# A change to a kernel

A Trainium2 kernel in Tile for eight cores. Each change is traced through the code before it is run; then its result is given, and at the end why.

## The inputs

From the reference program:

~~~python
D_MODEL = 1024
BATCH = 1
SEQ = 256
DEPTH = 2
D_FF = 2816
CHUNK = 128
A_GROUPS = 4
A_GROUP_CH = 128
A_HALF = A_GROUPS * A_GROUP_CH
N_HEADS = 8
HEAD_DIM = 64
ATT_W = N_HEADS * HEAD_DIM
IDX_HEADS = 8
IDX_DIM = 64
TOPK_MAX = 256
Q_BLOCK = 128
ROPE_THETA = 10000.0
EPS = 1e-6
SPLIT_SIZES = (A_HALF, A_HALF, ATT_W, ATT_W, ATT_W, IDX_HEADS * IDX_DIM, IDX_DIM, IDX_HEADS, D_MODEL, D_MODEL)
SPLIT_POINTS = tuple(int(v) for v in np.cumsum(SPLIT_SIZES)[:-1])
N_IN = int(sum(SPLIT_SIZES))
kernel_name = "hybrid_gmlp_dsa_macaron"
_drawn_inputs = setup_float32
def setup_float32(seed: int = 0) -> dict:
    key = jax.random.key(0)
    ks = jax.random.split(key, 20)
    f32 = jnp.float32
    def nrm(k, shape, scale):
        return jax.random.normal(k, shape, f32) * scale
    def gain(k, shape):
        return 1.0 + 0.05 * jax.random.normal(k, shape, f32)
    return {
        "x": jax.random.normal(ks[0], (BATCH, SEQ, D_MODEL), f32),
        "ffn1_norm": gain(ks[1], (DEPTH, D_MODEL)),
        "ffn1_w_gu": nrm(ks[2], (DEPTH, D_MODEL, 2 * D_FF), D_MODEL ** -0.5),
        "ffn1_w_down": nrm(ks[3], (DEPTH, D_FF, D_MODEL), D_FF ** -0.5),
        "mix_norm": gain(ks[4], (DEPTH, D_MODEL)),
        "w_in": nrm(ks[5], (DEPTH, D_MODEL, N_IN), D_MODEL ** -0.5),
        "b_gate": nrm(ks[6], (DEPTH, 2 * D_MODEL), 0.02),
        "gmlp_ln_g": gain(ks[7], (DEPTH, A_HALF)),
        "gmlp_ln_b": nrm(ks[8], (DEPTH, A_HALF), 0.02),
        "gmlp_w_s": nrm(ks[9], (DEPTH, A_GROUPS, CHUNK, CHUNK), 0.5 * CHUNK ** -0.5),
        "gmlp_b_s": 1.0 + 0.1 * jax.random.normal(ks[10], (DEPTH, A_GROUPS, CHUNK), f32),
        "w_pa": nrm(ks[11], (DEPTH, A_HALF, D_MODEL), A_HALF ** -0.5),
        "w_pb": nrm(ks[12], (DEPTH, ATT_W, D_MODEL), ATT_W ** -0.5),
        "w_out": nrm(ks[13], (DEPTH, D_MODEL, D_MODEL), D_MODEL ** -0.5),
        "ffn2_norm": gain(ks[14], (DEPTH, D_MODEL)),
        "ffn2_w_gu": nrm(ks[15], (DEPTH, D_MODEL, 2 * D_FF), D_MODEL ** -0.5),
        "ffn2_w_down": nrm(ks[16], (DEPTH, D_FF, D_MODEL), D_FF ** -0.5),
        "final_norm": gain(ks[17], (D_MODEL,)),
    }
def setup_float32(seed=0):
    import zlib
    import numpy as np
    out = dict(_drawn_inputs(seed))
    spreads = {}
    factors = {'b_gate': 8.0, 'gmlp_ln_g': 5.261, 'gmlp_ln_b': 8.0}
    for name, (base, spread) in spreads.items():
        noise = np.random.default_rng([zlib.crc32(name.encode()), seed]).standard_normal(out[name].shape)
        drawn = base * np.exp(spread * noise) if base else spread * noise
        out[name] = __import__('jax').numpy.asarray(drawn.astype(out[name].dtype))
    for name, factor in factors.items():
        out[name] = (out[name] * factor).astype(out[name].dtype)
    return out
def setup_inputs():
    return {k: jnp.asarray(v).astype(jnp.bfloat16) for k, v in setup_float32(0).items()}
~~~

## The kernel

This version passes the check below.

~~~python
from contextlib import ExitStack
import numpy as np
import ml_dtypes
from concourse import bass, mybir
BF = mybir.dt.bfloat16
F32 = mybir.dt.float32
AF = mybir.ActivationFunctionType
OP = mybir.AluOpType
AX = mybir.AxisListType
ALL = [list(range(8))]
C8 = ("core_a", "core_b", "hbm")
C4 = ("core_a", "core_b")
D, T, L, FF = 1024, 256, 2, 2816
FS = FF // 8
NEG = -1.0e30
SENT = -3.0e38
EPS = 1e-6
ATT = 64 ** -0.5
MT = [(0, 128), (128, 128), (256, 96)]
GC = 0.7978845608028654
GK = 0.044715
def input_shard_spec():
    return {
        "mix_norm": (None, C8),
        "ffn2_norm": (None, C8),
        "final_norm": (C8,),
        "ffn1_w_down": (None, C8, None),
        "ffn2_w_down": (None, C8, None),
        "gmlp_ln_g": (None, C8),
        "gmlp_ln_b": (None, C8),
        "gmlp_w_s": (None, C4, None, None),
        "gmlp_b_s": (None, C4, None),
        "w_pa": (None, None, C8),
        "w_pb": (None, None, C8),
        "w_out": (None, None, C8),
    }
def _tables():
    bf = ml_dtypes.bfloat16
    p = np.arange(128)
    t = np.arange(T, dtype=np.float64)
    inv = 10000.0 ** (-(2.0 * (p % 32)) / 64.0)
    ang = inv[:, None] * t[None, :]
    cos = np.cos(ang)
    sin = np.sin(ang) * np.where((p % 64) < 32, -1.0, 1.0)[:, None]
    ident = np.eye(128)
    sel = np.zeros((128, 2, 8))
    for g in range(2):
        sel[p, g, g * 4 + p // 32] = 1.0
    cf = np.concatenate([cos, sin, ident, sel.reshape(128, 16)], axis=1).astype(np.float32)
    perm = np.zeros((128, 128))
    swap = (p // 64) * 64 + ((p % 64) + 32) % 64
    perm[swap, p] = 1.0
    delta = (p[:, None] % 32 == np.arange(32)[None, :]).astype(np.float64)
    tril = np.tril(np.ones((128, 128)))
    rep = np.zeros((128, 128))
    rep[p % 32, p] = 1.0
    ones = np.tile(np.array([[1.0 / D, 4.0 / D]]), (128, 1))
    cb = np.concatenate([ident, perm, delta, ones, tril, rep], axis=1).astype(bf)
    s = np.arange(T)
    cz = np.zeros((8, 32, T), np.float32)
    for r in range(8):
        tok = np.concatenate([c * 128 + r * 16 + np.arange(16) for c in range(2)])
        cz[r] = np.where(s[None, :] <= tok[:, None], 0.0, NEG)
    return cf, cb, cz
def kernel(tc, ins, outs):
    nc = tc.nc
    PE, DVE, ACT, POOL, SP = nc.tensor, nc.vector, nc.scalar, nc.gpsimd, nc.sync
    cf_np, cb_np, cz_np = _tables()
    cf_d = nc.inline_tensor(cf_np, name="cf_tab")
    cb_d = nc.inline_tensor(cb_np, name="cb_tab")
    cz_d = nc.inline_tensor(cz_np, name="cz_tab")
    out = outs[0]
    pid_sp = SP.partition_id()
    pid_v = DVE.partition_id()
    ET = mybir.EngineType
    with ExitStack() as es:
        P = es.enter_context(tc.sbuf_pool(name="persist", bufs=1))
        WP = es.enter_context(tc.sbuf_pool(name="wts", bufs=2))
        W2 = es.enter_context(tc.sbuf_pool(name="work", bufs=2))
        PS = es.enter_context(tc.psum_pool(name="ps", bufs=2))
        es.enter_context(tc.manual_schedule(engines={ET.PE, ET.DVE, ET.Activation, ET.Pool, ET.SP}))
        def dep(inst, on):
            tc.add_manual_dep(inst.ins, on.ins.name, mybir.DependencyInfo(
                mybir.DependencyClass.Sync, mybir.DependencyReason.DATA), reason="pace")
        queue = []
        def enq(cost, o, i, **kw):
            queue.append((cost, o, i, kw))
        def pump(budget, after=None):
            while queue and budget > 0:
                c, o, i, kw = queue.pop(0)
                q = SP.dma_start(o, i, **kw)
                if after is not None:
                    dep(q, after)
                budget -= c
        wgu, wd, mw = {}, {}, [{} for _ in range(L)]
        def plan_gu(f, l, parts=(0, 1), step=2):
            if (f, l) not in wgu:
                wgu[f, l] = WP.tile([128, 8, 2, FS], BF, name="wgu")
            t = wgu[f, l]
            src = ins[f"ffn{f}_w_gu"][l].rearrange("(k p) (g c) -> p k g c", p=128, g=2)
            for q in parts:
                for kh in range(0, 8, step):
                    enq(.275 * step, t[:, kh:kh + step, q, :], src[:, kh:kh + step, q, bass.ds(pid_sp * FS, FS)])
        def plan_d(f, l):
            t = WP.tile([128, 3, D], BF, name="wd")
            wd[f, l] = t
            src = ins[f"ffn{f}_w_down"][l]
            for j, (o, m) in enumerate(MT):
                enq(0.75, t[0:m, j, :], src[o:o + m, :])
        def w1(l, nm, shape, dt=BF):
            t = WP.tile(shape, dt, name=nm, bufs=1)
            mw[l][nm] = t
            return t
        def plan_qk1(l):
            wi = ins["w_in"][l].rearrange("(k p) n -> p k n", p=128)
            t = w1(l, "qk1", [128, 8, 128])
            enq(.75, t[:, :, 0:64], wi[:, :, bass.ds(pid_sp * 64 + 2560, 64)])
            enq(.75, t[:, :, 64:128], wi[:, :, 3072:3136])
        def plan_mix1(l):
            wi = ins["w_in"][l].rearrange("(k p) n -> p k n", p=128)
            t = w1(l, "wi", [128, 8, 8])
            enq(.45, t[:], wi[:, :, 3136:3144])
            t = w1(l, "vvu", [128, 8, 192])
            enq(.75, t[:, :, 0:64], wi[:, :, bass.ds(pid_sp * 64 + 512, 64)])
            enq(.75, t[:, :, 64:128], wi[:, :, bass.ds(pid_sp * 64, 64)])
            enq(.75, t[:, :, 128:192], wi[:, :, bass.ds(pid_sp * 64 + 2048, 64)])
            t = w1(l, "qk2", [128, 8, 128])
            enq(.75, t[:, :, 0:64], wi[:, :, bass.ds(pid_sp * 64 + 1024, 64)])
            enq(.75, t[:, :, 64:128], wi[:, :, bass.ds(pid_sp * 64 + 1536, 64)])
        def plan_g(l):
            wi = ins["w_in"][l].rearrange("(k p) n -> p k n", p=128)
            t = w1(l, "g", [128, 8, 2, 128])
            for j in range(2):
                for k in range(0, 8, 4):
                    enq(.75, t[:, k:k + 4, j, :], wi[:, k:k + 4, bass.ds(pid_sp * 128 + 3144 + j * 1024, 128)])
        def plan_small(l):
            t = w1(l, "ws", [128, 128])
            enq(.2, t[:], ins["gmlp_w_s"][l, 0])
            t = w1(l, "bs", [128, 1])
            enq(.06, t[:], ins["gmlp_b_s"][l].rearrange("o p -> p o"), allow_slow_non_contiguous=True)
            t = w1(l, "lng", [128, 2, 64])
            enq(.1, t[:, 0, :], ins["gmlp_ln_g"][l:l + 1, :].broadcast_to([128, 64]))
            enq(.1, t[:, 1, :], ins["gmlp_ln_b"][l:l + 1, :].broadcast_to([128, 64]))
            t = w1(l, "bg", [128, 2])
            for j in range(2):
                enq(.06, t[:, j:j + 1], ins["b_gate"][l:l + 1, bass.ds(pid_sp * 128 + j * 1024, 128)].rearrange("o p -> p o"), allow_slow_non_contiguous=True)
        def plan_mix3(l):
            pa = w1(l, "pa", [64, 8, 128])
            pb = w1(l, "pb", [64, 8, 128])
            wo = w1(l, "wo", [128, 8, 128])
            enq(.75, pa[:], ins["w_pa"][l].rearrange("(r p) n -> p r n", p=64))
            enq(.75, pb[:], ins["w_pb"][l].rearrange("(r p) n -> p r n", p=64))
            wos = ins["w_out"][l].rearrange("(r p) n -> p r n", p=128)
            for k in range(0, 8, 4):
                enq(.75, wo[:, k:k + 4], wos[:, k:k + 4])
        xin = P.tile([128, 2, D], BF, name="xin")
        cb = P.tile([128, cb_np.shape[1]], BF, name="cb")
        identb, permb = cb[:, 0:128], cb[:, 128:256]
        delta32, onesb, trilb, repb = cb[:, 256:288], cb[:, 288:290], cb[:, 290:418], cb[:, 418:546]
        g0 = P.tile([8, 128], BF, name="g0")
        SP.dma_start(xin[:, 0, :], ins["x"][0, 0:128, :])
        SP.dma_start(cb[:, 0:128], cb_d[:, 0:128])
        SP.dma_start(g0[:], ins["ffn1_norm"][0].rearrange("(k p) -> k p", p=128))
        SP.dma_start(xin[:, 1, :], ins["x"][0, 128:256, :])
        plan_gu(1, 0)
        pump(99)
        plan_d(1, 0)
        pump(99)
        SP.dma_start(cb[:, 128:546], cb_d[:, 128:546])
        xown = P.tile([128, 2, 128], BF, name="xown")
        SP.dma_start(xown[:], ins["x"][0].rearrange("(c p) f -> p c f", p=128)[:, :, bass.ds(pid_sp * 128, 128)])
        gains = P.tile([128, 7], BF, name="gains")
        for j, nm in ((2, "mix_norm"), (4, "ffn2_norm")):
            SP.dma_start(gains[:, j:j + 2], ins[nm].rearrange("l p -> p l"), allow_slow_non_contiguous=True)
        SP.dma_start(gains[:, 1:2], ins["ffn1_norm"][1:2, bass.ds(pid_sp * 128, 128)].rearrange("l p -> p l"), allow_slow_non_contiguous=True)
        SP.dma_start(gains[:, 6:7], ins["final_norm"].rearrange("(p o) -> p o", o=1), allow_slow_non_contiguous=True)
        cf = P.tile([128, cf_np.shape[1]], F32, name="cf")
        cosT, sinT, identf = cf[:, 0:256], cf[:, 256:512], cf[:, 512:640]
        sel = cf[:, 640:656].rearrange("p (g h) -> p g h", g=2)
        cz = P.tile([32, T], F32, name="cz")
        plan_qk1(0)
        enq(1.0, cf[:], cf_d[:, :])
        enq(.2, cz[:], cz_d[bass.ds(pid_sp, 1), :, :].rearrange("o p s -> (o p) s"))
        pump(99)
        plan_mix1(0)
        warm_t = P.tile([128, 512], BF, name="warm")
        POOL.memset(warm_t[:], 0.0)
        mhalf = P.tile([128, 2], F32, name="mhalf")
        DVE.memset(mhalf[:], -0.5)
        hids = [P.tile([128, 384], BF, name=f"hid{h}") for h in range(2)]
        for t in hids:
            POOL.memset(t[:, FS:384], 0.0)
        gainf = P.tile([128, 7], F32, name="gainf")
        lnsc = P.tile([128, 4], F32, name="lnsc")
        for j in range(4):
            DVE.memset(lnsc[:, j:j + 1], (-1.0 if j % 2 == 0 else 1.0) / 512)
        gainh = P.tile([128, 7], F32, name="gainh")
        xT = P.tile([128, 2, 128], F32, name="xT")
        xTg = P.tile([128, 2, 128], F32, name="xTg")
        xgt = [P.tile([128, 8, 128], BF, name=f"xg{i}") for i in range(4)]
        NX = 6 * L
        ssg = [P.tile([128, 8, 1], F32, name=f"ssg{i}") for i in range(NX)]
        rst = [P.tile([128, 8, 128], BF, name=f"rs{i}") for i in range(4)]
        qx = P.tile([128, 8, 2, 16], BF, name="qx")
        qxa = P.tile([128, 8, 2, 16], BF, name="qxa")
        kag = P.tile([128, 8, T], BF, name="kag")
        vag = P.tile([128, 8, 128], BF, name="vag")
        lst = P.tile([128, 8, 4], F32, name="lst")
        uag = P.tile([64, 8, T], BF, name="uag")
        oag = [P.tile([64, 8, 4, 32], BF, name=f"oag{g}") for g in range(2)]
        zag = [P.tile([128, 8, 128], BF, name=f"zag{h}") for h in range(2)]
        shared = xgt + ssg + rst + [qx, qxa, kag, vag, lst, uag] + oag + zag
        nex = 2 * NX + 4 * L + L * 10
        cc = es.enter_context(tc.collective(
            replica_groups=ALL, sems=nex, shared_outs=[t[:] for t in shared]))
        sems = list(cc.sems)
        def bcast(dst, src, dst_tile, repeat=None, rearrange=None, sizes=None):
            s = sems.pop(0)
            inc = cc.remote_dma_broadcast_einops(dst, src, remote_sem=s, repeat=repeat, rearrange=rearrange, sizes=sizes)
            cc.wait_inc(s, inc, acquire=[dst_tile[:]])
        act = ACT.activation
        cnt = [0]
        def warm(n, cols=512, after=None):
            ps = PS.tile([128, 512], F32, name="w", bufs=1)
            for _ in range(n):
                i = PE.matmul(ps[:, 0:cols], warm_t[:, 0:128], warm_t[:, 0:cols], start=True, stop=True)
                if after is not None:
                    dep(i, after)
        def publish(h, ps, half, gi, final=False):
            o = Src()
            o.n = cnt[0]
            cnt[0] += 1
            o.x = xgt[o.n % 4]
            gs = gainh if half else gainf
            coef = 0.5 if half else 1.0
            o.x4 = 0 if gi in (2, 3, 6) else 1
            xb = W2.tile([128, 128], BF, name="xb", bufs=3)
            o.xb = DVE.scalar_tensor_tensor(xb[:], ps[:], gs[:, gi:gi + 1], xTg[:, h, :], OP.mult, OP.add)
            if final:
                pt = PS.tile([128, 128], BF, name="c")
                PE.transpose(pt[:], xb[:], identb)
            else:
                bcast(o.x[:], xb[:], o.x, repeat="R p f -> S p R f")
            DVE.scalar_tensor_tensor(xT[:, h, :], ps[:], coef, xT[:, h, :], OP.mult, OP.add)
            o.sq = W2.tile([128, 128], BF, name="sq")
            act(o.sq[:], xT[:, h, :], AF.Square)
            if final:
                xb = W2.tile([128, 128], BF, name="xbT", bufs=2)
                DVE.tensor_copy(xb[:], pt[:])
                bcast(o.x[:], xb[:], o.x, repeat="R p f -> S p R f")
            return o
        def publish2(o):
            p1 = PS.tile([128, 1], F32, name="c")
            PE.matmul(p1[:], o.sq[:], onesb[:, o.x4:o.x4 + 1], start=True, stop=True)
            ss = W2.tile([128, 1], F32, name="ss", bufs=3)
            DVE.tensor_scalar(ss[:], p1[:], (4.0 if o.x4 else 1.0) * EPS / 8, None, OP.add)
            n = o.n
            bcast(ssg[n][:], ss[:], ssg[n], repeat="R p f -> S p R f")
            def ssq():
                v = W2.tile([128, 1], F32, name="v", bufs=3)
                DVE.tensor_reduce(v[:], ssg[n][:, :, 0], AX.X, OP.add)
                return v
            o.ssq = ssq
        def regain(gnext):
            act(xTg[:], xT[:], AF.Copy, scale=gainf[:, gnext:gnext + 1])
        class Src:
            pass
        def rstd(o):
            v = o.ssq()
            r = W2.tile([128, 1], F32, name="r", bufs=4)
            POOL.tensor_tensor(r[:], v[:], mhalf[:, 0:1], OP.pow)
            return r
        def rbc(r, dst):
            ps = PS.tile([128, 128], F32, name="c")
            PE.matmul(ps[:], r[:].broadcast_to([128, 128]), identf, start=True, stop=True)
            act(dst, ps[:], AF.Copy)
        def ffn(f, l, S, gi, ri, final=False, pumps=(0, 0, 0, 0), first=None, pre_mix=lambda: None):
            wg, w_d = wgu[f, l], wd[f, l]
            st8 = [Src(), Src()]
            def dgr(h):
                o = st8[h]
                o.dg = W2.tile([128, 128], BF, name="dgr")
                DVE.tensor_scalar(o.dg[:], identb, o.r[:], o.r[:], OP.mult, OP.mult)
            def gmm(h):
                o = st8[h]
                o.pg = PS.tile([128, FS], F32, name="a")
                for k in range(8):
                    i = PE.matmul(o.pg[:], S[h].x[:, k, :], wg[:, k, 0, :], start=k == 0, stop=k == 7)
                    if k == 0:
                        first = i
                return first
            def umm(h):
                o = st8[h]
                o.pu = PS.tile([128, FS], F32, name="b", bufs=1)
                for k in range(8):
                    i = PE.matmul(o.pu[:], S[h].x[:, k, :], wg[:, k, 1, :], start=k == 0, stop=k == 7)
                return i
            def gate(h):
                o = st8[h]
                th = W2.tile([128, FS], BF, name="th")
                act(th[:], o.pg[:], AF.Tanh, scale=o.r[:])
                o.a = W2.tile([128, FS], F32, name="a")
                DVE.scalar_tensor_tensor(o.a[:], th[:], 1.0, o.pg[:], OP.add, OP.mult)
            def hid(h):
                o = st8[h]
                DVE.tensor_tensor(hids[h][:, 0:FS], o.pu[:], o.a[:], OP.mult)
            def tr(h, eng):
                o = st8[h]
                pt = PS.tile([128, 3, 128], F32, name="c")
                for j in range(3):
                    PE.matmul(pt[:, j, :], hids[h][:, j * 128:j * 128 + 128], o.dg[:], start=True, stop=True)
                o.hT = W2.tile([128, 3, 128], BF, name="hT")
                if eng is ACT:
                    act(o.hT[:], pt[:], AF.Copy)
                else:
                    DVE.tensor_copy(o.hT[:], pt[:])
            def down(h, q):
                o = st8[h]
                if q == 0:
                    o.st = W2.tile([128, 8, 128], BF, name="st")
                pd = PS.tile([128, 4, 128], F32, name="d")
                for ft in range(4):
                    fo = (q * 4 + ft) * 128
                    for j, (c0, m) in enumerate(MT):
                        i = PE.matmul(pd[:, ft, :], w_d[0:m, j, fo:fo + 128], o.hT[0:m, j, :], start=j == 0, stop=j == 2)
                if q == 0:
                    act(o.st[:, 0:4, :], pd[:], AF.Copy)
                else:
                    DVE.tensor_copy(o.st[:, 4:8, :], pd[:])
                    rr = rst[(ri * 2 + h) % 4]
                    bcast(rr[:], o.st[:], rr, rearrange="R p S f -> S p R f")
                return i
            def summ(h):
                rr = rst[(ri * 2 + h) % 4]
                ps = PS.tile([128, 128], F32, name="c")
                for k in range(8):
                    PE.matmul(ps[:], identb, rr[:, k, :], start=k == 0, stop=k == 7)
                return publish(h, ps, False, gi, final)
            st8[0].r = rstd(S[0])
            i = gmm(0)
            pump(pumps[0], i)
            if first:
                st8[1].r = rstd(S[1])
                gmm(1)
                gate(0)
                dgr(0)
                umm(0)
                hid(0)
                gate(1)
                dgr(1)
                umm(1)
                tr(0, ACT)
                first()
            else:
                umm(0)
                gate(0)
                dgr(0)
                st8[1].r = rstd(S[1])
                regain(gi)
                gmm(1)
                hid(0)
                tr(0, ACT)
                gate(1)
                umm(1)
                dgr(1)
            down(0, 0)
            hid(1)
            tr(1, DVE)
            i = down(0, 1)
            pump(pumps[1], i)
            down(1, 0)
            i = down(1, 1)
            pump(pumps[2], i)
            pre_mix()
            warm(4)
            o0 = summ(0)
            o1 = summ(1)
            publish2(o0)
            publish2(o1)
            warm(3)
            return [o0, o1]
        def swap_w(l):
            m = mw[l]
            m["qk1s"] = WP.tile([128, 8, 128], BF, name="qk1s", bufs=1)
            sw = m["qk1s"][:].rearrange("p k (b h c) -> p (k b) h c", b=2, h=2)
            so = m["qk1"][:].rearrange("p k (b h c) -> p (k b) h c", b=2, h=2)
            for q in range(2):
                DVE.tensor_copy(sw[:, :, q, :], so[:, :, 1 - q, :])
        def setup(l):
            m = mw[l]
            wm = W2.tile([128, 128], BF, name="wm")
            DVE.tensor_tensor(wm[:], m["ws"][:], trilb, OP.mult)
            pw = PS.tile([128, 128], BF, name="c")
            PE.transpose(pw[:], wm[:], identb)
            m["wsT"] = WP.tile([128, 128], BF, name="wsT", bufs=1)
            act(m["wsT"][:], pw[:], AF.Copy)
            m["bgf"] = WP.tile([128, 2], F32, name="bgf", bufs=1)
            DVE.tensor_scalar(m["bgf"][:], m["bg"][:], 0.5, None, OP.mult)
            m["bsf"] = WP.tile([128, 1], F32, name="bsf", bufs=1)
            DVE.tensor_scalar(m["bsf"][:], m["bs"][:], 0.5, None, OP.mult)
            m["lnf"] = WP.tile([128, 2, 64], F32, name="lnf", bufs=1)
            DVE.tensor_scalar(m["lnf"][:], m["lng"][:], 0.5, None, OP.mult)
        def mixer(l, S, gi, pumps):
            m = mw[l]
            R1 = W2.tile([128, 2, 128], BF, name="R1", bufs=1)
            QK = W2.tile([128, 2, 128], BF, name="QK", bufs=1)
            rb = W2.tile([128, 2, 128], F32, name="rb", bufs=1)
            hown = W2.tile([128, 8, 4, 2, 16], BF, name="hown", bufs=1)
            vt = W2.tile([128, 2, 64], BF, name="vt", bufs=1)
            ls = W2.tile([128, 2, 2], F32, name="ls", bufs=1)
            yy = W2.tile([128, 2, 128], F32, name="yy", bufs=1)
            r, xs_, x2_, y_ = [None] * 2, [None] * 2, [None] * 2, [None] * 2
            first_mm = [None]
            def qkmm(w, h, tag="a"):
                pa = PS.tile([128, 128], F32, name=tag, bufs=1 if tag == "b" else 2)
                for k in range(8):
                    i = PE.matmul(pa[:], w[:, k, :], S[h].x[:, k, :], start=k == 0, stop=k == 7)
                    if k == 0:
                        first_mm[0] = i
                return pa
            def cs(tab, h):
                return tab[:, h * 128:h * 128 + 128]
            def index_q(h):
                pa = qkmm(m["qk1"], h)
                i0 = first_mm[0]
                pb = qkmm(m["qk1s"], h, "b")
                t1 = W2.tile([128, 128], F32, name="t1")
                t2 = W2.tile([128, 128], F32, name="t2")
                DVE.tensor_tensor(t1[:], pa[:], cs(cosT, h), OP.mult)
                DVE.tensor_tensor(t2[:], pb[:], cs(sinT, h), OP.mult)
                DVE.tensor_tensor(R1[0:64, h, :], t1[0:64], t2[0:64], OP.add)
                return (t1, t2), i0
            def index_k(h, t):
                t1, t2 = t
                DVE.tensor_tensor(t1[64:128], t1[64:128], t2[64:128], OP.add)
                DVE.tensor_tensor(R1[64:128, h, :], t1[64:128], rb[64:128, h, :], OP.mult)
            def vvu(h):
                pv = PS.tile([128, 192], F32, name="d")
                for k in range(8):
                    PE.matmul(pv[:], S[h].x[:, k, :], m["vvu"][:, k, :], start=k == 0, stop=k == 7)
                return pv
            def vvu_ev(h, pv):
                xs_[h] = W2.tile([128, 128], F32, name="gx")
                act(xs_[h][:], pv[:, 0:128], AF.Copy, scale=r[h][:])
                x2_[h] = W2.tile([128, 128], F32, name="gx2")
                act(x2_[h][:], pv[:, 0:128], AF.Square, scale=r[h][:])
                act(vt[:, h, :], pv[:, 128:192], AF.Copy, scale=r[h][:])
            def gelu1(h):
                x, x2 = xs_[h], x2_[h]
                DVE.scalar_tensor_tensor(x2[:], x2[:], 1.0 / GK, x[:], OP.add, OP.mult)
                y_[h] = W2.tile([128, 128], F32, name="gth")
                act(y_[h][:], x2[:], AF.Tanh, scale=GC * GK)
            def gelu2(h):
                th = y_[h]
                y_[h] = yy[:, h, :]
                DVE.scalar_tensor_tensor(yy[:, h, :], th[:], 1.0, xs_[h][:], OP.add, OP.mult)
                jk = W2.tile([128, 64], F32, name="jk2")
                act(jk[:], yy[:, h, 0:64], AF.Copy, accum_out=ls[:, h, 0:1])
                act(jk[:], yy[:, h, 0:64], AF.Square, accum_out=ls[:, h, 1:2])
            def own(h):
                DVE.tensor_copy(hown[:, :, :, h, :], S[h].x[:, :, bass.ds(pid_v * 16, 16)].unsqueeze(2).broadcast_to([128, 8, 4, 16]))
            def qk_evict(h, pa):
                xf = W2.tile([128, 128], F32, name="xf")
                act(xf[:], pa[:], AF.Copy)
                xs = W2.tile([128, 128], BF, name="xs")
                act(xs[:], pa[:], AF.Copy)
                return xf, xs
            def qk_perm(xs):
                pb = PS.tile([128, 128], F32, name="b", bufs=1)
                PE.matmul(pb[:], permb, xs[:], start=True, stop=True)
                pf = W2.tile([128, 128], F32, name="pf")
                act(pf[:], pb[:], AF.Copy)
                return pf
            def qk_fin(h, xf, pf):
                POOL.tensor_tensor(xf[:], xf[:], cs(cosT, h), OP.mult)
                POOL.tensor_tensor(pf[:], pf[:], cs(sinT, h), OP.mult)
                POOL.tensor_tensor(xf[:], xf[:], pf[:], OP.add)
                POOL.tensor_tensor(QK[:, h, :], xf[:], rb[:, h, :], OP.mult)
            r[0] = rstd(S[0])
            ta, i = index_q(0)
            pump(pumps[0], i)
            rbc(r[0], rb[:, 0, :])
            r[1] = rstd(S[1])
            index_k(0, ta)
            tb, _ = index_q(1)
            bcast(qx[64:128], R1[0:64].rearrange("p c (s q) -> p c s q", s=8), qx, rearrange="R p c S q -> S p R c q")
            rbc(r[1], rb[:, 1, :])
            pvA = vvu(0)
            own(0)
            own(1)
            index_k(1, tb)
            vvu_ev(0, pvA)
            pvB = vvu(1)
            pwi = PS.tile([128, 8], F32, name="c")
            for k in range(8):
                PE.matmul(pwi[:], hown[:, k].rearrange("p g c q -> p (g c q)"), m["wi"][:, k, :], start=k == 0, stop=k == 7)
            Wg = W2.tile([128, 2, 32], BF, name="Wg", bufs=1)
            wcol = W2.tile([128, 2], F32, name="wcol", bufs=1)
            for g in range(2):
                jk = W2.tile([128, 8], F32, name="jk")
                DVE.scalar_tensor_tensor(jk[:], pwi[:], 1.0, sel[:, g, :], OP.mult, OP.mult, accum_out=wcol[:, g:g + 1])
            for g in range(2):
                DVE.tensor_scalar(Wg[:, g, :], delta32, wcol[:, g:g + 1], None, OP.mult)
            gelu1(0)
            kif = R1[64:128].rearrange("p c t -> p (c t)")
            qf = qx[64:128].rearrange("p r c q -> p (r c q)")
            rl = W2.tile([128, 2, T], BF, name="rl", bufs=1)
            psc = []
            for g in range(2):
                p_ = PS.tile([128, T], F32, name="a")
                PE.matmul(p_[:], qf[:, g * 128:g * 128 + 128], kif, start=True, stop=True)
                psc.append(p_)
            act(rl[:, 0, :], psc[0][:], AF.Relu)
            DVE.tensor_scalar(rl[:, 1, :], psc[1][:], 0.0, None, OP.max)
            vvu_ev(1, pvB)
            paA = qkmm(m["qk2"], 0, "d")
            gelu1(1)
            pss = PS.tile([32, T], F32, name="c")
            for g in range(2):
                PE.matmul(pss[:], Wg[:, g, :], rl[:, g, :], start=g == 0, stop=g == 1)
            work = W2.tile([32, T], F32, name="wk", bufs=1)
            DVE.tensor_tensor(work[:], pss[:], cz[:], OP.add)
            paB = qkmm(m["qk2"], 1, "d")
            xfA, xsA = qk_evict(0, paA)
            pfA = qk_perm(xsA)
            xfB, xsB = qk_evict(1, paB)
            pfB = qk_perm(xsB)
            qk_fin(0, xfA, pfA)
            gelu2(0)
            gelu2(1)
            bcast(lst[:], ls[:].rearrange("p h c -> p (h c)"), lst, repeat="R p f -> S p R f")
            qk_fin(1, xfB, pfB)
            bcast(qxa[64:128], QK[0:64].rearrange("p c (s q) -> p c s q", s=8), qxa, rearrange="R p c S q -> S p R c q")
            bcast(kag[64:128], QK[64:128].rearrange("p c t -> p (c t)"), kag, repeat="R p f -> S p R f")
            bcast(vag[:], vt[:].rearrange("p c d -> p (c d)"), vag, repeat="R p f -> S p R f")
            tg = []
            def gates(j):
                p_ = PS.tile([128, 2, 128], F32, name="a")
                for h in range(2):
                    for k in range(8):
                        PE.matmul(p_[:, h, :], m["g"][:, k, j, :], S[h].x[:, k, :], start=k == 0, stop=k == 7)
                gs = W2.tile([128, 2, 128], F32, name="gs")
                act(gs[:], p_[:], AF.Copy)
                th = W2.tile([128, 2, 128], F32, name=f"tg{j}", bufs=1)
                tg.append((gs, th))
            def gates_fin():
                for j in range(2):
                    gs, th = tg[j]
                    POOL.tensor_tensor(gs[:], gs[:], rb[:], OP.mult)
            st4 = W2.tile([128, 4], F32, name="st4")
            st42 = st4[:].rearrange("p (h c) -> p h c", h=2)
            m2 = W2.tile([128, 2], F32, name="m2")
            lr = W2.tile([128, 2], F32, name="lr")
            nb = W2.tile([128, 2], F32, name="nb")
            uT = W2.tile([64, 2, 128], BF, name="uT", bufs=1)
            vf = W2.tile([128, 2, 64], F32, name="vf", bufs=1)
            vn = W2.tile([128, 2, 64], BF, name="vn", bufs=1)
            def ln_rs():
                POOL.tensor_tensor(lr[:], m2[:], mhalf[:], OP.pow)
                POOL.tensor_tensor(nb[:], st42[:, :, 0], lr[:], OP.mult)
                for h in range(2):
                    act(vf[:, h, :], yy[:, h, 0:64], AF.Identity, scale=lr[:, h:h + 1], bias=nb[:, h:h + 1])
                    POOL.tensor_tensor(vf[:, h, :], vf[:, h, :], m["lnf"][:, 0, :], OP.mult)
                    POOL.tensor_tensor(vn[:, h, :], vf[:, h, :], m["lnf"][:, 1, :], OP.add)
            def mix(h):
                pm = PS.tile([128, 64], F32, name="a")
                PE.matmul(pm[:], m["wsT"][:], vn[:, h, :], start=True, stop=True)
                ub = W2.tile([128, 64], BF, name="ub")
                DVE.scalar_tensor_tensor(ub[:], pm[:], m["bsf"][:], yy[:, h, 64:128], OP.add, OP.mult)
                pu = PS.tile([64, 128], BF, name="c")
                PE.transpose(pu[:], ub[:], identb)
                act(uT[:, h, :], pu[:], AF.Copy)
            def uag_send():
                bcast(uag[:], uT[:].rearrange("p h t -> p (h t)"), uag, repeat="R p f -> S p R f")
            psA = [None, None]
            def heads(g):
                psA[g] = PS.tile([128, T], F32, name="d")
                for j in range(4):
                    h8 = g * 4 + j
                    PE.matmul(psA[g][j * 32:j * 32 + 32, :], qxa[64:128, h8].rearrange("p c q -> p (c q)"), kag[64:128, h8, :],
                              start=True, stop=False, skip_group_check=True)
            fill = {
                0: [lambda: gates(0)],
                1: [lambda: gates(1)],
                3: [lambda: heads(0)],
                4: [lambda: heads(1)],
                6: [lambda: DVE.tensor_reduce(st4[:], lst[:].rearrange("p r c -> p c r"), AX.X, OP.add)],
                7: [lambda: DVE.tensor_tensor(st4[:], st4[:], lnsc[:], OP.mult)],
                8: [lambda: DVE.tensor_tensor(m2[:], st42[:, :, 0], st42[:, :, 0], OP.mult)],
                9: [lambda: DVE.tensor_tensor(m2[:], st42[:, :, 1], m2[:], OP.subtract)],
                10: [lambda: DVE.tensor_scalar(m2[:], m2[:], 0.0, 4 * EPS, OP.max, OP.add), ln_rs],
                11: [lambda: regain(gi)],
                14: [lambda: mix(0)],
                15: [lambda: mix(1), uag_send, gates_fin],
            }
            step = 0
            for it in range(8):
                m8 = W2.tile([32, 8], F32, name="m8")
                i = DVE.max(m8[:], work[:])
                pump(pumps[1], i)
                for f_ in fill.get(step, ()):
                    f_()
                step += 1
                i = DVE.match_replace(work[:], m8[:], work[:], SENT)
                if 4 <= it <= 6:
                    warm(2, after=i)
                for f_ in fill.get(step, ()):
                    f_()
                step += 1
            for g in range(2):
                PE.matmul(psA[g][:], repb[0:32], czb[:], start=False, stop=False, skip_group_check=True)
            mkb = W2.tile([32, T], BF, name="mkb", bufs=1)
            i = DVE.tensor_scalar(mkb[:], work[:], -2.0e38, NEG, OP.is_gt, OP.mult)
            for g in range(2):
                PE.matmul(psA[g][:], repb[0:32], mkb[:], start=False, stop=True, skip_group_check=True)
            for j in range(2):
                act(tg[j][1][:], tg[j][0][:], AF.Tanh, scale=0.5, bias=m["bgf"][:, j:j + 1])
            prs = []
            for g in range(2):
                mx = W2.tile([128, 1], F32, name="mx")
                DVE.tensor_reduce(mx[:], psA[g][:], AX.X, OP.max)
                nm = W2.tile([128, 1], F32, name="nm")
                DVE.tensor_scalar(nm[:], mx[:], -ATT, None, OP.mult)
                pr = W2.tile([128, T], BF, name="pr")
                sme = W2.tile([128, 1], F32, name="sme")
                act(pr[:], psA[g][:], AF.Exp, scale=ATT, bias=nm[:], accum_out=sme[:])
                prs.append((pr, sme))
            dgs = []
            for g in range(2):
                rc = W2.tile([128, 1], F32, name="rc")
                DVE.reciprocal(rc[:], prs[g][1][:])
                dg = W2.tile([128, 128], BF, name="dg")
                i = DVE.tensor_scalar(dg[:], identb, rc[:], None, OP.mult)
                dgs.append(dg)
                if g == 0:
                    pump(pumps[2], i)
            pTs = []
            for g in range(2):
                pt = PS.tile([128, 2, 128], F32, name="a")
                for j in range(2):
                    PE.matmul(pt[:, j, :], prs[g][0][:, j * 128:j * 128 + 128], dgs[g][:], start=True, stop=True)
                pT = W2.tile([128, 2, 128], BF, name="pT")
                if g == 0:
                    act(pT[:], pt[:], AF.Copy)
                else:
                    DVE.tensor_copy(pT[:], pt[:])
                pTs.append(pT)
            for g in range(2):
                po = PS.tile([64, 4, 32], F32, name="d")
                for j in range(4):
                    for kb in range(2):
                        PE.matmul(po[:, j, :], vag[:, g * 4 + j, kb * 64:kb * 64 + 64], pTs[g][:, kb, j * 32:j * 32 + 32], start=kb == 0, stop=kb == 1)
                ob = W2.tile([64, 4, 32], BF, name="ob")
                if g == 0:
                    act(ob[:], po[:], AF.Copy)
                else:
                    i = DVE.tensor_copy(ob[:], po[:])
                bcast(oag[g][:].rearrange("p r h q -> p r (h q)"), ob[:].rearrange("p h q -> p (h q)"), oag[g], repeat="R p f -> S p R f")
            pump(pumps[3], i)
            zas = []
            for h in range(2):
                py = PS.tile([128, 128], F32, name="c")
                for k in range(8):
                    PE.matmul(py[:], m["pa"][:, k, :], uag[:, k, h * 128:h * 128 + 128], start=k == 0, stop=k == 7)
                za = W2.tile([128, 128], F32, name="za")
                DVE.scalar_tensor_tensor(za[:], tg[0][1][:, h, :], 1.0, py[:], OP.add, OP.mult)
                zas.append(za)
            for h in range(2):
                py = PS.tile([128, 8, 16], F32, name="a")
                for k in range(8):
                    PE.matmul(py[:], m["pb"][:, k, :], oag[k // 4][:, :, k % 4, h * 16:h * 16 + 16], start=k == 0, stop=k == 7)
                zb = W2.tile([128, 128], F32, name="zb")
                DVE.scalar_tensor_tensor(zb[:], tg[1][1][:, h, :], 1.0, py[:].rearrange("p r q -> p (r q)"), OP.add, OP.mult)
                z = W2.tile([128, 128], BF, name="z")
                DVE.tensor_tensor(z[:], zb[:], zas[h][:], OP.add)
                bcast(zag[h][:], z[:], zag[h], repeat="R p f -> S p R f")
            warm(3)
            res = []
            for h in range(2):
                po = PS.tile([128, 128], F32, name="a")
                for k in range(8):
                    PE.matmul(po[:], m["wo"][:, k, :], zag[h][:, k, :], start=k == 0, stop=k == 7)
                res.append(publish(h, po, True, gi))
            for o in res:
                publish2(o)
            return res
        warm(4)
        pgm = PS.tile([128, 8], BF, name="c")
        PE.transpose(pgm[:], g0[:], identb[0:8, 0:8])
        g0f = P.tile([128, 8], F32, name="g0f")
        DVE.tensor_copy(g0f[:], pgm[:])
        S0 = []
        for h in range(2):
            o = Src()
            xt = xgt[2 + h]
            o.x = xt
            ss0 = P.tile([128, 1], F32, name=f"ss0_{h}")
            S0.append((o, xt, ss0))
        def load_x(h):
            o, xt, ss0 = S0[h]
            for q in range(2):
                pt = PS.tile([128, 4, 128], BF, name="d")
                for j in range(4):
                    k = q * 4 + j
                    PE.transpose(pt[:, j, :], xin[:, h, k * 128:k * 128 + 128], identb)
                DVE.tensor_tensor(xt[:, q * 4:q * 4 + 4, :], pt[:], g0f[:, q * 4:q * 4 + 4].unsqueeze(2).broadcast_to([128, 4, 128]), OP.mult)
            jk = W2.tile([128, D], BF, name="jkx", bufs=1)
            act(jk[:], xin[:, h, :], AF.Square, scale=2.0 * D ** -0.5, accum_out=ss0[:])
            DVE.tensor_scalar(ss0[:], ss0[:], 4 * EPS, None, OP.add)
            o.ssq = lambda: ss0
        load_x(0)
        czb = P.tile([32, T], BF, name="czb")
        started = []
        load_x(1)
        def own_x():
            DVE.tensor_copy(gainf[:, 1:7], gains[:, 1:7])
            DVE.tensor_scalar(gainh[:, 1:7], gainf[:, 1:7], 0.5, None, OP.mult)
            for h in range(2):
                pt = PS.tile([128, 128], BF, name="c")
                PE.transpose(pt[:], xown[:, h, :], identb)
                act(xT[:, h, :], pt[:], AF.Copy)
            regain(2)
            DVE.tensor_copy(czb[:], cz[:])
        S = [s[0] for s in S0]
        plan_small(0)
        plan_g(0)
        for l in range(L):
            last = l == L - 1
            g2 = 6 if last else 1
            S = ffn(1, l, S, 2 + l, 2 * l, pumps=((4.2, .6, .1), (6.4, .6, .1))[l],
                    first=own_x if l == 0 else None, pre_mix=lambda: (swap_w(l), setup(l)))
            plan_mix3(l)
            if l == 0:
                plan_gu(2, l)
                plan_d(2, l)
                plan_gu(1, l + 1)
            S = mixer(l, S, 4 + l, (1.4, .75, .7, 1.0))
            if not last:
                plan_d(1, l + 1)
                plan_qk1(l + 1)
                plan_mix1(l + 1)
                plan_small(l + 1)
                plan_g(l + 1)
            S = ffn(2, l, S, g2, 2 * l + 1, final=last, pumps=(6.4, .6, .1))
            if not last:
                plan_gu(2, l + 1)
                plan_d(2, l + 1)
        for h in range(2):
            rr = rstd(S[h])
            ot = W2.tile([128, D], BF, name="ot", bufs=2)
            DVE.tensor_scalar(ot[:], S[h].x[:].rearrange("p r f -> p (r f)"), rr[:], None, OP.mult)
            SP.dma_start(out[0, h * 128:h * 128 + 128, :], ot[:])
~~~

## The check

Each version is built for the chip and then run in the instruction-level simulator with its race detector on. The run must end, and the outputs must be finite and agree with the reference within bounds. A version can fail by a data race, a semaphore race, a deadlock, NaN or inf, wrong values, a read of memory that it has not written, or a refusal by the build. The simulator fills memory that was never written with NaN and refuses most reads of bytes that still belong to an earlier tile. Tile gives a tile its slot at its first write; tiles of one tag take their slots in the order in which the code first writes them, while other ready work may be reordered; a deadlock over slots is found when the kernel is built.

## Change 1, to the kernel above

~~~diff
--- before.py
+++ after.py
@@ -181,6 +181,7 @@
         plan_qk1(0)
         enq(1.0, cf[:], cf_d[:, :])
         enq(.2, cz[:], cz_d[bass.ds(pid_sp, 1), :, :].rearrange("o p s -> (o p) s"))
+        plan_small(0)
         pump(99)
         plan_mix1(0)
         warm_t = P.tile([128, 512], BF, name="warm")
@@ -338,6 +339,8 @@
                 return publish(h, ps, False, gi, final)
             st8[0].r = rstd(S[0])
             i = gmm(0)
+            if not first:
+                publish2(S[1])
             pump(pumps[0], i)
             if first:
                 st8[1].r = rstd(S[1])
@@ -371,13 +374,11 @@
             down(1, 0)
             i = down(1, 1)
             pump(pumps[2], i)
-            pre_mix()
-            warm(4)
+            warm(2)
             o0 = summ(0)
             o1 = summ(1)
             publish2(o0)
-            publish2(o1)
-            warm(3)
+            pre_mix()
             return [o0, o1]
         def swap_w(l):
             m = mw[l]
@@ -478,7 +479,9 @@
                 POOL.tensor_tensor(QK[:, h, :], xf[:], rb[:, h, :], OP.mult)
             r[0] = rstd(S[0])
             ta, i = index_q(0)
+            publish2(S[1])
             pump(pumps[0], i)
+            own(0)
             rbc(r[0], rb[:, 0, :])
             r[1] = rstd(S[1])
             index_k(0, ta)
@@ -486,11 +489,9 @@
             bcast(qx[64:128], R1[0:64].rearrange("p c (s q) -> p c s q", s=8), qx, rearrange="R p c S q -> S p R c q")
             rbc(r[1], rb[:, 1, :])
             pvA = vvu(0)
-            own(0)
             own(1)
             index_k(1, tb)
             vvu_ev(0, pvA)
-            pvB = vvu(1)
             pwi = PS.tile([128, 8], F32, name="c")
             for k in range(8):
                 PE.matmul(pwi[:], hown[:, k].rearrange("p g c q -> p (g c q)"), m["wi"][:, k, :], start=k == 0, stop=k == 7)
@@ -499,9 +500,8 @@
             for g in range(2):
                 jk = W2.tile([128, 8], F32, name="jk")
                 DVE.scalar_tensor_tensor(jk[:], pwi[:], 1.0, sel[:, g, :], OP.mult, OP.mult, accum_out=wcol[:, g:g + 1])
-            for g in range(2):
-                DVE.tensor_scalar(Wg[:, g, :], delta32, wcol[:, g:g + 1], None, OP.mult)
-            gelu1(0)
+            DVE.tensor_scalar(Wg[:, 0, :], delta32, wcol[:, 0:1], None, OP.mult)
+            pvB = vvu(1)
             kif = R1[64:128].rearrange("p c t -> p (c t)")
             qf = qx[64:128].rearrange("p r c q -> p (r c q)")
             rl = W2.tile([128, 2, T], BF, name="rl", bufs=1)
@@ -511,10 +511,11 @@
                 PE.matmul(p_[:], qf[:, g * 128:g * 128 + 128], kif, start=True, stop=True)
                 psc.append(p_)
             act(rl[:, 0, :], psc[0][:], AF.Relu)
+            act(Wg[:, 1, :], delta32, AF.Copy, scale=wcol[:, 1:2])
             DVE.tensor_scalar(rl[:, 1, :], psc[1][:], 0.0, None, OP.max)
+            gelu1(0)
             vvu_ev(1, pvB)
             paA = qkmm(m["qk2"], 0, "d")
-            gelu1(1)
             pss = PS.tile([32, T], F32, name="c")
             for g in range(2):
                 PE.matmul(pss[:], Wg[:, g, :], rl[:, g, :], start=g == 0, stop=g == 1)
@@ -526,13 +527,17 @@
             xfB, xsB = qk_evict(1, paB)
             pfB = qk_perm(xsB)
             qk_fin(0, xfA, pfA)
-            gelu2(0)
-            gelu2(1)
-            bcast(lst[:], ls[:].rearrange("p h c -> p (h c)"), lst, repeat="R p f -> S p R f")
-            qk_fin(1, xfB, pfB)
-            bcast(qxa[64:128], QK[0:64].rearrange("p c (s q) -> p c s q", s=8), qxa, rearrange="R p c S q -> S p R c q")
-            bcast(kag[64:128], QK[64:128].rearrange("p c t -> p (c t)"), kag, repeat="R p f -> S p R f")
-            bcast(vag[:], vt[:].rearrange("p c d -> p (c d)"), vag, repeat="R p f -> S p R f")
+            fill0 = [lambda: gelu1(1), lambda: (gelu2(0), gelu2(1))]
+            late = []
+            def qk_send():
+                qk_fin(1, xfB, pfB)
+                for f_ in late:
+                    f_()
+            def stat_send():
+                bcast(lst[:], ls[:].rearrange("p h c -> p (h c)"), lst, repeat="R p f -> S p R f")
+            late.append(lambda: bcast(qxa[64:128], QK[0:64].rearrange("p c (s q) -> p c s q", s=8), qxa, rearrange="R p c S q -> S p R c q"))
+            late.append(lambda: bcast(kag[64:128], QK[64:128].rearrange("p c t -> p (c t)"), kag, repeat="R p f -> S p R f"))
+            late.append(lambda: bcast(vag[:], vt[:].rearrange("p c d -> p (c d)"), vag, repeat="R p f -> S p R f"))
             tg = []
             def gates(j):
                 p_ = PS.tile([128, 2, 128], F32, name="a")
@@ -560,8 +565,8 @@
                 POOL.tensor_tensor(nb[:], st42[:, :, 0], lr[:], OP.mult)
                 for h in range(2):
                     act(vf[:, h, :], yy[:, h, 0:64], AF.Identity, scale=lr[:, h:h + 1], bias=nb[:, h:h + 1])
-                    POOL.tensor_tensor(vf[:, h, :], vf[:, h, :], m["lnf"][:, 0, :], OP.mult)
-                    POOL.tensor_tensor(vn[:, h, :], vf[:, h, :], m["lnf"][:, 1, :], OP.add)
+                POOL.tensor_tensor(vf[:], vf[:], m["lnf"][:, 0:1, :].broadcast_to([128, 2, 64]), OP.mult)
+                POOL.tensor_tensor(vn[:], vf[:], m["lnf"][:, 1:2, :].broadcast_to([128, 2, 64]), OP.add)
             def mix(h):
                 pm = PS.tile([128, 64], F32, name="a")
                 PE.matmul(pm[:], m["wsT"][:], vn[:, h, :], start=True, stop=True)
@@ -572,6 +577,9 @@
                 act(uT[:, h, :], pu[:], AF.Copy)
             def uag_send():
                 bcast(uag[:], uT[:].rearrange("p h t -> p (h t)"), uag, repeat="R p f -> S p R f")
+            def causal():
+                for g in range(2):
+                    PE.matmul(psA[g][:], repb[0:32], czb[:], start=False, stop=False, skip_group_check=True)
             psA = [None, None]
             def heads(g):
                 psA[g] = PS.tile([128, T], F32, name="d")
@@ -580,18 +588,16 @@
                     PE.matmul(psA[g][j * 32:j * 32 + 32, :], qxa[64:128, h8].rearrange("p c q -> p (c q)"), kag[64:128, h8, :],
                               start=True, stop=False, skip_group_check=True)
             fill = {
-                0: [lambda: gates(0)],
-                1: [lambda: gates(1)],
+                0: [fill0[0], lambda: gates(0)],
+                1: [fill0[1], stat_send, qk_send, lambda: gates(1)],
                 3: [lambda: heads(0)],
-                4: [lambda: heads(1)],
+                4: [lambda: heads(1), causal],
                 6: [lambda: DVE.tensor_reduce(st4[:], lst[:].rearrange("p r c -> p c r"), AX.X, OP.add)],
                 7: [lambda: DVE.tensor_tensor(st4[:], st4[:], lnsc[:], OP.mult)],
                 8: [lambda: DVE.tensor_tensor(m2[:], st42[:, :, 0], st42[:, :, 0], OP.mult)],
                 9: [lambda: DVE.tensor_tensor(m2[:], st42[:, :, 1], m2[:], OP.subtract)],
                 10: [lambda: DVE.tensor_scalar(m2[:], m2[:], 0.0, 4 * EPS, OP.max, OP.add), ln_rs],
                 11: [lambda: regain(gi)],
-                14: [lambda: mix(0)],
-                15: [lambda: mix(1), uag_send, gates_fin],
             }
             step = 0
             for it in range(8):
@@ -602,19 +608,20 @@
                     f_()
                 step += 1
                 i = DVE.match_replace(work[:], m8[:], work[:], SENT)
-                if 4 <= it <= 6:
+                if 3 <= it <= 6:
                     warm(2, after=i)
                 for f_ in fill.get(step, ()):
                     f_()
                 step += 1
-            for g in range(2):
-                PE.matmul(psA[g][:], repb[0:32], czb[:], start=False, stop=False, skip_group_check=True)
             mkb = W2.tile([32, T], BF, name="mkb", bufs=1)
             i = DVE.tensor_scalar(mkb[:], work[:], -2.0e38, NEG, OP.is_gt, OP.mult)
             for g in range(2):
                 PE.matmul(psA[g][:], repb[0:32], mkb[:], start=False, stop=True, skip_group_check=True)
-            for j in range(2):
-                act(tg[j][1][:], tg[j][0][:], AF.Tanh, scale=0.5, bias=m["bgf"][:, j:j + 1])
+            mix(0)
+            mix(1)
+            uag_send()
+            gates_fin()
+            warm(2)
             prs = []
             for g in range(2):
                 mx = W2.tile([128, 1], F32, name="mx")
@@ -653,6 +660,8 @@
                 ob = W2.tile([64, 4, 32], BF, name="ob")
                 if g == 0:
                     act(ob[:], po[:], AF.Copy)
+                    for j in range(2):
+                        act(tg[j][1][:], tg[j][0][:], AF.Tanh, scale=0.5, bias=m["bgf"][:, j:j + 1])
                 else:
                     i = DVE.tensor_copy(ob[:], po[:])
                 bcast(oag[g][:].rearrange("p r h q -> p r (h q)"), ob[:].rearrange("p h q -> p (h q)"), oag[g], repeat="R p f -> S p R f")
@@ -681,8 +690,7 @@
                 for k in range(8):
                     PE.matmul(po[:], m["wo"][:, k, :], zag[h][:, k, :], start=k == 0, stop=k == 7)
                 res.append(publish(h, po, True, gi))
-            for o in res:
-                publish2(o)
+            publish2(res[0])
             return res
         warm(4)
         pgm = PS.tile([128, 8], BF, name="c")
@@ -722,29 +730,28 @@
             regain(2)
             DVE.tensor_copy(czb[:], cz[:])
         S = [s[0] for s in S0]
-        plan_small(0)
         plan_g(0)
         for l in range(L):
             last = l == L - 1
             g2 = 6 if last else 1
-            S = ffn(1, l, S, 2 + l, 2 * l, pumps=((4.2, .6, .1), (6.4, .6, .1))[l],
+            S = ffn(1, l, S, 2 + l, 2 * l, pumps=((4.2, 0, .1), (5.6, 0, .1))[l],
                     first=own_x if l == 0 else None, pre_mix=lambda: (swap_w(l), setup(l)))
-            plan_mix3(l)
             if l == 0:
-                plan_gu(2, l)
-                plan_d(2, l)
+                plan_mix3(l)
+            plan_gu(2, l)
+            plan_d(2, l)
+            if l == 0:
                 plan_gu(1, l + 1)
             S = mixer(l, S, 4 + l, (1.4, .75, .7, 1.0))
             if not last:
                 plan_d(1, l + 1)
                 plan_qk1(l + 1)
+                plan_small(l + 1)
                 plan_mix1(l + 1)
-                plan_small(l + 1)
                 plan_g(l + 1)
-            S = ffn(2, l, S, g2, 2 * l + 1, final=last, pumps=(6.4, .6, .1))
-            if not last:
-                plan_gu(2, l + 1)
-                plan_d(2, l + 1)
+                plan_mix3(l + 1)
+            S = ffn(2, l, S, g2, 2 * l + 1, final=last, pumps=(6, 0, .1))
+        publish2(S[1])
         for h in range(2):
             rr = rstd(S[h])
             ot = W2.tile([128, D], BF, name="ot", bufs=2)
~~~

### Trace

1. Hunks in order.
 - `plan_small(0)` moves before the prologue's `pump(99)`.
 - `ffn` and `mixer` take over `publish2(S[1])` from the producer (tags "c", "ss"; `ssg`; one semaphore each).
 - `pre_mix()` moves after `summ`/`publish2(o0)`; the `warm` calls (tag "w") change.
 - `own(0)` moves up; `vvu(1)` (tag "d") moves below `pwi`.
 - `Wg[:, 1]` moves to ACT. `gelu1(1)`, `gelu2`, the `lst` send, `qk_fin(1)` and the qxa/kag/vag sends move into fills 0 and 1.
 - `vf`/`vn` become whole-tile POOL ops with broadcast `lnf`.
 - The `czb` matmuls become `causal` at step 4. `mix`, `uag_send` and `gates_fin` go after the `mkb` matmuls, and the gate Tanh after the first `ob`.
 - Weight plans and pump budgets change; a last `publish2(S[1])` follows the loop.

2. Is every weight issued before it is read? `pump` pops while the budget is above 0. The prologue's `pump(99)` now issues qk1(0), cf, cz and small(0). The queue then holds mix1(0) (.45 and five .75) and g(0) (four .75).
 In `ffn(1,0)` the 4.2 pump issues exactly mix1: 4.2−.45 rounds to 3.75, then five .75 reach 0. The 0 pump issues nothing; .1 issues one g. `swap_w(0)` and `setup(0)` read qk1, ws, bs, lng, bg, all issued.

3. Mixer 0. The queue is g×3, pa, pb, wo×2, gu(2,0)×8 at .55, d(2,0)×3, gu(1,1)×8. The 1.4 pump issues two g (j0 k4:8, j1 k0:4). Trip 0's pump issues the last g before `gates(0)` and `gates(1)` in that trip. Trips 1 to 4 issue pa, pb, wo, wo. Trips 5 to 7 issue two gu each (.75−.55 = .2). The .7 pump issues the last two gu, and 1.0 issues two d. pa, pb and wo precede their reads. The third d heads the next queue.

4. `ffn(2,0)`, pump 6: d .75, gu(1,1) 4.4, leaving .85, then two d(1,1). The .1 pump issues the third. wgu(2,0) is complete before `gmm`, and wd(2,0) before `down`.
 `ffn(1,1)`, pump 5.6: qk1 1.5 leaves 4.1; small .58 leaves 3.52; .45 leaves 3.07; five .75 run 2.32, 1.57, .82, .07, −.68. All of mix1(1) is issued, ahead of `swap_w(1)`, `setup(1)` and the mixer. The .1 pump issues one g.

5. Mixer 1 holds g×3, mix3(1)×4, gu(2,1)×8, d(2,1)×3: the same head as mixer 0, so the same trips issue them in time. One d remains and goes first in `ffn(2,1)`. `mix3(1)` is planned once only, under `not last`, and mixer 1 finds `mw[1]["pa"]`. No unissued weight read remains.

6. Weight slots. `wgu` has two: (1,0), (2,0), (1,1), (2,1) alternate, and each earlier reader is traced before the reusing DMA. gu(1,1) is issued in `ffn(2,0)`, after `ffn(1,0)`; gu(2,1) in mixer 1, after `ffn(2,0)`. The single-slot mixer tiles of layer 1 are issued from `ffn(1,1)` on, after mixer 0. SP never waits on a reader placed behind it.

7. Is `ssq` defined for every consumer? The producers publish index 0. Index 1 is published in mixer 0, `ffn(2,0)`, `ffn(1,1)`, mixer 1, `ffn(2,1)` and after the loop, each before `rstd(S[1])`. `ffn(1,0)` has `first`, and its `S0` entries carry `ssq` lambdas. The name `first` inside `gmm` is local to it, so the outer test is sound. Twelve `ssg` sends remain.

8. `o.sq` has two slots and lives longer now. `publish(0)` and `publish(1)` fill both, and `publish2(S[1])` reads the second before any later `publish`. No overwrite.

9. Semaphores: 24 publishes, 8 reduce sends, 20 mixer sends make 52; `nex = 2*12 + 8 + 20` is 52. Each is popped once, and all cores run one trace, so numbering matches.

10. Could a peer overwrite a shared buffer early now that `ssg` is late? Publish n overwrites `xgt[n%4]` last used four publishes earlier. For n=4, written at the end of `ffn(2,0)`, readers are in mixer 0. A core reaches it only after receiving every peer's `rst`, which follows that peer's mixer on PE and its data chain. `rst` alternates over four and is ordered likewise. kag, vag, uag and lst recur a layer later, behind such exchanges. The moved `ssg` was not the only link.

11. PSUM slots in the mixer. Tag "d" runs pvA, pvB, paA, paB, psA0, psA1, po0, po1. pvA is read by `vvu_ev(0)` and pvB by `vvu_ev(1)` before paA and paB; `qk_evict` precedes heads; the Exp readers precede po. Tag "a" runs index tiles, psc, gates, pm, pt, the py of `pb` and the po of `wo`: each pair is evicted before reuse. Tag "c" gains p1, read at once by DVE; pu is read by ACT before py. No slot cycle.

12. Engine order. DVE: `pwi` reads, `Wg[:,0]`, the max into `rl[:,1]`, `gelu1(0)`. ACT: `vvu_ev(0)`, Relu, `Wg[:,1]`, Tanh, `vvu_ev(1)`. `wcol` comes from earlier DVE instructions, and psc needs only qx and R1, not pvB's eviction. In fill 1, `gelu2` feeds `ls` before `stat_send`; `qk_fin(1)` precedes its three sends. Heads at steps 3 and 4 follow those sends. The new trip-3 `warm` waits for a match_replace behind the `lst` reduce; peers send `lst` at step 1 with no wait on that warm. No cycle across cores.

13. `causal` at step 4 is the boldest move. `heads` use rows 64–127 with `start=True` per column quadrant; `causal` uses rows 0–31 with `start=False` over all quadrants of the same bank. The bits are set by `heads` and nothing else starts in those banks before `mkb` adds, so the sum is unchanged and `czb` was written in `own_x`.
 Does the new nearness collide? The Trainium skill's PSUM page says different row tiles may not write one bank at once. Order is heads(0), heads(1), causal(0), causal(1). Between writers of psA[0] stand the four heads(1) matmuls on the same array tiles. Between writers of psA[1] stands causal(0), on the same row tile as causal(1). The TensorE page states that matmuls start and end in program order, so causal(0) cannot end before heads(1). That alone does not separate two row tiles, so a small doubt stays.

14. Operands. ACT Copy with a [128,1] fp32 scale and bf16 output follows the ACTIVATE form and stays in SBUF. POOL reads `vf` and `lnf` and writes `vf` and `vn`, in SBUF only; `[128,1,64]` broadcasts to `[128,2,64]`. `vf` is written by both ACT calls first. The Tanh reads `gs` after `gates_fin` and `bgf` after `setup`; `za` and `zb` read `tg` later. `uag` is sent before the `pa` matmuls. `own(0)` writes its half of `hown` before `pwi`.

15. Arithmetic keeps the same terms and order, so values should hold. Space does not grow. The riskiest access is `causal` beside `heads`, where step 13 leaves a small doubt; the budgets of steps 2 to 5 close. The forecast is a pass.

Verdict before the run: it passes the check (chance of passing: 87 in 100).

### Result

The version passed the check.

## Why change 1 passed

A near version read memory that it had not written, or went out of bounds:

~~~text
concourse.bass_interp.WorkerFailure: Worker process crashed during simulation: 2 (exit code 1), 4 (exit code 1), 5 (exit code 1), 6 (exit code 1), 7 (exit code 1)
Worker 2 raised RuntimeError: Attempt to read data for sbuf tensor bg_245 (id: 67) accessed memory that's uninitialized
(The other workers' errors are in this exception's `raised`, and on stderr.)
~~~

From that version to this one:

~~~diff
--- before.py
+++ after.py
@@ -182,4 +182,5 @@
         enq(1.0, cf[:], cf_d[:, :])
         enq(.2, cz[:], cz_d[bass.ds(pid_sp, 1), :, :].rearrange("o p s -> (o p) s"))
+        plan_small(0)
         pump(99)
         plan_mix1(0)
@@ -730,5 +731,4 @@
             DVE.tensor_copy(czb[:], cz[:])
         S = [s[0] for s in S0]
-        plan_small(0)
         plan_g(0)
         for l in range(L):
@@ -737,8 +737,9 @@
             S = ffn(1, l, S, 2 + l, 2 * l, pumps=((4.2, 0, .1), (5.6, 0, .1))[l],
                     first=own_x if l == 0 else None, pre_mix=lambda: (swap_w(l), setup(l)))
-            plan_mix3(l)
             if l == 0:
-                plan_gu(2, l)
-                plan_d(2, l)
+                plan_mix3(l)
+            plan_gu(2, l)
+            plan_d(2, l)
+            if l == 0:
                 plan_gu(1, l + 1)
             S = mixer(l, S, 4 + l, (1.4, .75, .7, 1.0))
@@ -746,11 +747,9 @@
                 plan_d(1, l + 1)
                 plan_qk1(l + 1)
+                plan_small(l + 1)
                 plan_mix1(l + 1)
-                plan_small(l + 1)
                 plan_g(l + 1)
+                plan_mix3(l + 1)
             S = ffn(2, l, S, g2, 2 * l + 1, final=last, pumps=(6, 0, .1))
-            if not last:
-                plan_gu(2, l + 1)
-                plan_d(2, l + 1)
         publish2(S[1])
         for h in range(2):
~~~

The place most likely to break is the budgeted weight queue: a DMA still in `queue` when its reader is traced has not written anything. The rule comes from the code (`while queue and budget > 0`) and the check, which refuses reads of unwritten memory.

Here `plan_small(0)` stands before the prologue's `pump(99)`, so all six small loads are issued before `ffn(1, 0)` and before `setup(0)`.

In the near version `plan_small(0)` came after `plan_mix1(0)`. The 4.2 pump then issues exactly mix1 (.45 + 5 × .75 = 4.2), leaving budget 0. The 0 pump issues nothing. The .1 pump pops one small load, `ws` at .2, and stops. `setup(0)` reads `m["ws"]`, which is issued, and next `m["bg"]` for `bgf`. The `bg` DMAs are still queued, so `bg` is unwritten. The message names `bg_245` and no layer; `setup(0)` is the first code that reads a `bg` tile, before any `bg` DMA is issued, so the run stops in layer 0.

The kernel before the change had `plan_small(0)` in the late place too, but its second pump was .6. That covers the .58 of small loads, so `bg` was issued before `pre_mix()`. With that pump at 0, the early `plan_small(0)` is what keeps the read sound.

The trace in hindsight. Step 2 decided it: it recounts the prologue pump and the 4.2, 0 and .1 pumps, and finds ws, bs, lng and bg issued before `setup(0)`. Steps 3 to 5 recount correctly: mixer trip 0 issues the last g, and 5.6 covers qk1 1.5, small .58 and mix1 4.2 because the pop that crosses zero is still issued. Step 9's 24 + 8 + 20 = 52 matches `nex`. The pass confirms the weight order, semaphore count and slots for the simulator. Step 13's "a small doubt stays" about `causal` beside `heads` on the chip is not settled by a simulator pass. No step rested on left-out lines.

To carry over. When a change cuts a pump budget or moves a `plan_*` call in a queue of costed DMAs, replay the queue with real costs, and confirm that every load is popped before the code that reads its tile is traced.
